# A change to a kernel

A Trainium2 kernel in raw Bass. Each change is traced through the code before it is run; then its result is given, and at the end why.

## The inputs

From the reference program:

~~~python
D_MODEL = 1024
BATCH = 1
SEQ = 256
DEPTH = 2
GRID_W = 64
CTX_LEN = 256
W_CONV = D_MODEL
W_LRU = D_MODEL
W_EVEN = W_CONV + W_LRU
N_LRU_HEADS = 8
LRU_HEAD_DIM = W_LRU // N_LRU_HEADS
CONV_WIDTH = 31
CONV_PAD = (15, 15)
SHORT_CONV_WIDTH = 4
SHORT_CONV_PAD = (2, 1)
LRU_C = 8.0
W_POOL = 2 * D_MODEL
POOL_WINDOWS = (2, 4, 8, 16)
N_POOL_GROUPS = len(POOL_WINDOWS)
POOL_GROUP_DIM = W_POOL // N_POOL_GROUPS
N_EVEN = (DEPTH + 1) // 2
N_ODD = DEPTH // 2
RMS_EPS = 1e-6
LN_EPS = 1e-5
DEPTH_2 = 1
A_HEADS = 4
A_DK = 128
A_DV = 128
A_KW = A_HEADS * A_DK
A_VW = A_HEADS * A_DV
A_CHUNK = 64
B_GROUPS = 4
B_GW = 128
B_W = B_GROUPS * B_GW
B_CHUNK = 2 * GRID_W
D_FF = -(-8 * D_MODEL // (3 * 256)) * 256
N_MOD = 6
EPS = 1e-6
CTX_STATE_COLS = 2 * A_KW + A_VW
IN_COLS = 3 * A_KW + 2 * A_VW + 2 * B_W + 2 * D_MODEL
_drawn_inputs = setup_inputs
def setup_inputs(seed=0):
    out = dict(first_inputs(seed))
    for name, value in second_inputs(seed + 1).items():
        if name != "x":
            out[name + "_2"] = value
    return out
def setup_inputs(seed=0):
    import zlib
    import numpy as np
    out = dict(_drawn_inputs(seed))
    spreads = {}
    factors = {'ev_conv_b': 8.0,
     'ev_ln_g': 5.793,
     'ev_ln_b': 21.59,
     'ev_b_r': 40.606,
     'ev_b_i': 21.451,
     'od_scale': 3.235,
     'ctx_2': 7.93,
     'c_ctx_2': 8.0,
     'b_mod_2': 5.358,
     'g_norm_a_2': 5.222,
     'ln_v_g_2': 8.0,
     'ln_v_b_2': 60.59,
     'b_s_2': 4.482}
    for name, (base, spread) in spreads.items():
        noise = np.random.default_rng([zlib.crc32(name.encode()), seed]).standard_normal(out[name].shape)
        drawn = base * np.exp(spread * noise) if base else spread * noise
        out[name] = __import__('jax').numpy.asarray(drawn.astype(out[name].dtype))
    for name, factor in factors.items():
        out[name] = (out[name] * factor).astype(out[name].dtype)
    return out
~~~

## The kernel

This version passes the check below. Parts that the changes do not touch are left out, as marked.

~~~python
from contextlib import ExitStack
import numpy as np
import concourse.bass as bass
from concourse import mybir
F32 = mybir.dt.float32
F32R = mybir.dt.float32r
I32 = mybir.dt.int32
ALU = mybir.AluOpType
ACT = mybir.ActivationFunctionType
P = 128
D = 1024
T = 256
KT = D // P
# ... lines 14 to 17 left out
GRID_W = 64
# ... lines 19 to 26 left out
FF = 2816
FT = FF // P
# ... lines 29 to 50 left out
ORDER = tiles_in_order()
TILE = {key: n for n, key in enumerate(ORDER)}
# ... lines 53 to 60 left out
        elif name in ("oa", "ob"):
            group = ("oab", t)
        elif name in ("d0", "d1", "d2"):
# ... lines 64 to 102 left out
        self.eng, self.sem, self.n = eng, sem, 0
    def do(self, ins):
        ins.then_inc(self.sem, 1)
        self.n = self.n + 1
        return self.n
    def sync(self, n=None):
        self.eng.wait_ge(self.sem, self.n if n is None else n)
def build(nc, ins, out):
    with ExitStack() as ctx:
        base = nc.sbuf_base + (-nc.sbuf_base) % 32
        def at(name, kib, shape, dt=F32):
            return nc.alloc_sbuf_tensor_at(name, [P] + shape, dt, offset=base + int(kib * 1024))
        def sem(name):
            return ctx.enter_context(nc.semaphore(name))
# ... lines 117 to 133 left out
        W = 94
# ... lines 135 to 138 left out
        def columns(n):
            used[0] += n
            assert used[0] <= 448
            return small[:, used[0] - n:used[0]]
        m0 = [at(f"m0_{k}", kib, [KT, 2 * P]) for k, kib in enumerate((48, 56, W, W + 8, W + 48, W + 56, W + 64, W + 96.25))]
# ... lines 144 to 174 left out
        sq1 = at("sq1", W + 8, [KT, T])
        t1 = at("t1", W + 56, [KT, T])
        dump = at("dump", W + 8, [D])
        PW = GRID_W + 16
        ROWS = T // GRID_W
        opad = at("opad", W + 16, [16, ROWS, PW])
        og = at("og", W + 36, [16, T])
        d_in = at("d_in", W + 52, [16, T])
# ... lines 183 to 188 stand in the diff
        yt = at("yt", W + 16, [4, 2, T])
        ctx2T = at("ctx2T", W, [KT, T])
        sqc = at("sqc", W + 16, [KT, T])
        sqx = at("sqx", W + 68, [KT, T])
        sq2 = at("sq2", W + 24, [KT, T])
# ... lines 194 to 220 left out
        ob = at("ob", W + 20, [HEADS, T])
# ... lines 222 to 225 left out
        ob_hi, ob_lo = at("ob_hi", W + 24, [HEADS, T], F32R), at("ob_lo", W + 28, [HEADS, T], F32R)
        m_hi, m_lo = at("m_hi", W + 60, [KT, T], F32R), at("m_lo", W + 88, [KT, T], F32R)
        mt = at("mt", W + 96.25, [2, 2, 2, T])
        sq4 = at("sq4", W, [KT, T])
        t4 = at("t4", W + 8, [KT, T])
# ... lines 231 to 236 stand in the diff
        xg = at("xg", W + 8, [KT, T])
        ps = [ctx.enter_context(nc.psum_tensor(f"ps{j}", [P, 2 * T], F32)) for j in range(BANKS)]
        px = [ctx.enter_context(nc.psum_tensor(f"px{j}", [P, 2 * T], F32)) for j in range(4)]
        raw_in = [sem(f"raw_in{j}") for j in range(RING)]
        w_hi_ready, w_lo_ready = sem("w_hi_ready"), sem("w_lo_ready")
        tile_done = sem("tile_done")
# ... lines 243 to 253 left out
        y_rounded, y_ready, ff_ready = sem("y_rounded"), sem("y_ready"), sem("ff_ready")
# ... lines 255 to 257 left out
        h_ready = sem("h_ready")
# ... lines 259 to 293 left out
        sg_dve, sg_act, sg_pe = sem("sg_dve"), sem("sg_act"), sem("sg_pe")
        stored = sem("stored")
        x3_ready = sem("x3_ready")
        ln_sq, ln_norm, ln_silu = sem("ln_sq"), sem("ln_norm"), sem("ln_silu")
        dve_step = sem("dve_step")
# ... lines 299 to 304 stand in the diff
        sc2 = [columns(KT), columns(KT)]
        sh2 = [columns(KT), columns(KT)]
        gate2, sc3, sh3, gate3 = columns(KT), columns(KT), columns(KT), columns(KT)
        tots, bls, mids, dec = columns(8), columns(16), columns(16), columns(16)
        lru_z, lru_nz, lru_nz2 = columns(2 * KT), columns(2 * KT), columns(2 * KT)
        lam_t = [columns(2 * KT) for _ in range(4)]
# ... lines 311 to 316 stand in the diff
        block = ctx.enter_context(nc.Block())
        def psum_of(name, t):
            return ps[PLACE[(name, t)][0]]
        def emptied(eng, name, t):
            bank, before = PLACE[(name, t)]
            eng.wait_ge(ps_free[bank], before + 1)
        def free_of(name, t):
            return ps_free[PLACE[(name, t)][0]]
        @block.sync
        def _(sp):
# ... lines 327 to 332 left out
            def weights(first, end):
                for n in range(first, end):
                    if n >= RING:
                        sp.wait_ge(tile_done, n - RING + 1)
# ... lines 337 to 348 left out
            weights(6, TILE[("gb", 4)] + RING)
# ... lines 350 to 352 left out
            weights(TILE[("gb", 4)] + RING, TILE[("og", 0)] + RING)
            sp.dma_start(ctx2T[:], ins["ctx2T"]).then_inc(in_ctx2, 16)
            weights(TILE[("og", 0)] + RING, TILE[("f", 0)] + RING)
# ... lines 356 to 358 left out
            weights(TILE[("f", 0)] + RING, NTILES)
            for n, (first, end) in enumerate(((0, 2), (2, 5), (5, 8))):
# ... lines 361 to 364 left out
        def _(pool):
            def loads(n):
# ... lines 367 to 369 left out
                elif n == 0:
# ... lines 371 to 373 left out
            def shifted_copies(t):
                emptied(pool, "va", t)
                if t >= 2:
                    pool.wait_ge(tile_done, TILE[("cv", t - 2)] + 1)
# ... lines 378 to 382 left out
            def add_up(bufs, signal, ready, n, step=1):
                before = [0] * len(bufs)
                for k in range(1, n):
                    for e, (dst, src) in enumerate(bufs):
                        pool.wait_ge(signal, ready + (step * k + e + 1 if step else 1))
# ... lines 388 to 395 left out
            for g in range(MOD_TILES // MOD_SLOTS):
                if g == 9:
                    pool.wait_ge(tile_done, TILE[("ou", 6)] + 1)
# ... lines 399 to 415 left out
        def _(pe):
# ... lines 417 to 436 left out
            def stats(bank, squares, ready, signal=sq_ready, tiles=KT, step=1):
                for k in range(tiles):
                    pe.wait_ge(signal, ready + step * k + 1)
# ... lines 440 to 442 left out
            def two_chunks(bank, squares, n, ready):
                pe.wait_ge(added, n)
                pe.matmul(bank[:, 0:T], ones, squares[:, 0, :], start=True, stop=False)
                pe.wait_ge(sq_ready, ready)
                pe.matmul(bank[:, 0:T], ones, squares[:, KT - 1, :], start=False, stop=True).then_inc(stat_done, 1)
# ... lines 448 to 456 left out
            def half(name, t, moving, width=T, ready=None, tiles=KT, first=True, last=True):
                w = weights(name, t)
                o = bank_of(name, t) if first else psum_of(name, t)
                for k in range(tiles):
                    if ready is not None:
                        pe.wait_ge(ready[0], ready[1] + k + 1)
                    mm = pe.matmul(o[:, 0:width], w[:, k, :], moving(k), start=(first and k == 0),
                                   stop=(last and k == tiles - 1))
                mm.then_inc(tile_done, 1)
# ... lines 466 to 473 left out
            def thirds(name, t, hi, lo, width=T, ready=None, tiles=KT, first=True, last=True):
                wh, wl = split_weights(name, t)
                o = bank_of(name, t) if first else psum_of(name, t)
                for k in range(tiles):
                    if ready is not None:
                        pe.wait_ge(ready[0], ready[1] + k + 1)
                    mm = three(o[:, 0:width], wh[:, k, :], wl[:, k, :], hi(k), lo(k), first and k == 0,
                               last and k == tiles - 1)
                mm.then_inc(tile_done, 1)
            def side_by_side(tiles, hi, lo, ready, take=True, last=True):
                for k in range(KT):
                    pe.wait_ge(ready[0], ready[1] + k + 1)
                    for name, t in tiles:
                        wh, wl = split_weights(name, t)
                        o = bank_of(name, t) if k == 0 and take else psum_of(name, t)
                        mm = three(o[:, 0:T], wh[:, k, :], wl[:, k, :], hi(k), lo(k), k == 0, last and k == KT - 1)
                        if k == KT - 1:
                            mm.then_inc(tile_done, 1)
            def keep_busy(n, bank=px[1]):
                for _ in range(n):
                    pe.matmul(bank[:, 0:P], ones, ones, start=True, stop=True)
# ... lines 495 to 500 left out
            def xb(t, k):
# ... lines 502 to 504 left out
                if k == KT - 1:
                    mm.then_inc(tile_done, 1)
# ... lines 507 to 529 left out
            def gates(head):
# ... lines 531 to 533 left out
                for b in range(4):
# ... lines 535 to 538 left out
                    mm.then_inc(tile_done if e == 1 and b == 3 else gates_pe, 1)
            def convolve(t):
# ... lines 541 to 547 left out
                mm.then_inc(tile_done, 1)
# ... lines 549 to 587 left out
            yb = (lambda k: yb_hi[:, k, :], lambda k: yb_lo[:, k, :])
            for t in range(4):
                thirds("ya", t, *ya, last=False, ready=(ya_ready, 0) if t == 0 else None)
            for t in range(4):
                thirds("yb", t, *yb, first=False, ready=(yb_ready, 0) if t == 0 else None)
            for t in range(4, KT):
# ... lines 594 to 606 stand in the diff
            for t in range(KT):
                w, o = weights("grp", t), bank_of("grp", t)
                pe.wait_ge(d_ready, t // 2 + 1)
                for e in range(2):
                    for k in range(4):
                        mm = pe.matmul(o[:, e * T:(e + 1) * T], w[:, 4 * e + k, :], d_in[:, 4 * (t // 2) + k, :],
                                       start=(k == 0), stop=(k == 3))
                mm.then_inc(tile_done, 1)
            for t0_ in range(0, KT, 4):
                for t in range(t0_, t0_ + 4):
                    thirds("oa", t, lambda k: y_hi[:, k, :], lambda k: y_lo[:, k, :], last=False,
                           ready=(y_ready, 0) if t == 0 else None)
                for t in range(t0_, t0_ + 4):
                    thirds("ob", t, lambda k: y_hi[:, KT + k, :], lambda k: y_lo[:, KT + k, :], first=False,
                           ready=(y_ready, KT) if t == 0 else None)
            both = ((h2o_hi, h2o_lo), (h2c_hi, h2c_lo))
            for t in range(4):
                wh, wl = split_weights("f", t)
                o = bank_of("f", t)
                for k in range(KT):
                    if t == 0:
                        pe.wait_ge(h_ready, KT + k + 1)
                    three(o[:, T:2 * T], wh[:, k, :], wl[:, k, :], h2c_hi[:, k, :], h2c_lo[:, k, :], k == 0, k == KT - 1)
                if t == 0:
                    two_chunks(px[0], sq2, 4, 4 * KT)
                    two_chunks(px[2], sqc, 4, 4 * KT)
            side_by_side([("f", t) for t in range(4)], lambda k: h2o_hi[:, k, :], lambda k: h2o_lo[:, k, :],
                         (h_ready, 2 * KT), take=False)
            def both_tokens(name, t):
                wh, wl = split_weights(name, t)
                o = bank_of(name, t)
                for s in range(2):
                    hi, lo = both[s]
                    for k in range(KT):
                        mm = three(o[:, s * T:(s + 1) * T], wh[:, k, :], wl[:, k, :], hi[:, k, :], lo[:, k, :], k == 0,
                                   k == KT - 1)
                mm.then_inc(tile_done, 1)
# ... lines 644 to 649 left out
            for s in range(2):
                for n in range(2):
                    for hd in range(HEADS):
                        if s == 0 and n == 0:
                            emptied(pe, "i", hd)
# ... lines 655 to 770 left out
            for t in range(HEADS):
                for name, hi, lo, ready in (("pa", oa_hi, oa_lo, oa_ready), ("pb", ob_hi, ob_lo, ob_ready)):
                    wh, wl = split_weights(name, t)
                    o = bank_of(name, t)
                    pe.wait_ge(ready, 1)
                    for e in range(2):
                        for k in range(4):
                            mm = three(o[:, e * T:(e + 1) * T], wh[:, 4 * e + k, :], wl[:, 4 * e + k, :], hi[:, k, :],
                                       lo[:, k, :], k == 0, k == 3)
                    mm.then_inc(tile_done, 1)
            wh, wl = split_weights("wo", 0)
            o = bank_of("wo", 0)
            for k in range(KT):
                pe.wait_ge(m_ready, k // 2 + 1)
                mm = three(o[:, 0:T], wh[:, k, :], wl[:, k, :], m_hi[:, k, :], m_lo[:, k, :], k == 0, k == KT - 1)
# ... lines 786 to 798 stand in the diff
                    thirds(name, t, lambda k: ff_hi[:, n * KT + k, :], lambda k: ff_lo[:, n * KT + k, :],
                           tiles=min(KT, FT - n * KT), first=(n == 0), last=(n == 2),
                           ready=(ff_ready, n * KT) if t == 0 else None)
            two_chunks(px[0], sq5, 8, 6 * KT)
        @block.scalar
        def _(act):
            S = Steps(act, act_step)
            split = [0]
            def highs(name, t):
                while split[0] < len(HALVED) and HALVED[split[0]] <= TILE[(name, t)]:
                    n = HALVED[split[0]]
                    act.wait_ge(raw_in[n % RING], 16 * (n // RING + 1))
                    if split[0] >= HI_RING:
                        act.wait_ge(tile_done, HALVED[split[0] - HI_RING] + 1)
                    act.activation(w_hi[split[0] % HI_RING][:], raw[n % RING][:], ACT.Copy).then_inc(w_hi_ready, 1)
                    split[0] += 1
            def done(name, t):
                highs(*ORDER[min(TILE[(name, t)] + RING - 2, NTILES - 1)])
                act.wait_ge(tile_done, TILE[(name, t)] + 1)
            def root_table():
                S.do(act.activation(warm, warm, ACT.Sqrt))
            def root_of_mean(stat, t, bank):
                act.wait_ge(stat_done, stat)
                act.activation(t, bank[:, 0:T], ACT.Sqrt, scale=1.0 / D, bias=eps_col).then_inc(sd_ready, 1)
            act.wait_ge(in_cc, 16)
            act.wait_ge(cc_clear, 1)
            act.activation(cc[:, :, 0:2], ccs.rearrange("p (k w) -> p k w", w=2), ACT.Silu).then_inc(cc_ready, 1)
# ... lines 826 to 833 left out
            for n in range(2):
                act.wait_ge(stat_done, n + 1)
                act.activation(t0[:, n, :], px[2 + n][:, 0:T], ACT.Sqrt, scale=1.0 / D, bias=eps_col).then_inc(sd_ready, 1)
            def rows_out(k):
# ... lines 838 to 840 left out
                act.activation(mrow[k % 2][:], px[k % 2][:, 0:2 * P], ACT.Copy).then_inc(mod0_out, 1)
            def first_high(k):
                for n, (src, w) in enumerate(((ctxT, 1), (xs, 0))):
                    act.wait_ge(pre0_ready, 2 * k + n + 1)
                    act.activation(h_hi[:, n, k, :], src[:, k, :], ACT.Identity, bias=modS[:, k, w:w + 1]).then_inc(h0_hi, 1)
            rows_out(0)
            rows_out(1)
            highs("xb", 0)
            for k in range(KT):
# ... lines 850 to 855 left out
                if k in (0, 1, 2):
                    highs("xb", k + 1)
                if k == 5:
                    highs("xb", 4)
            act.wait_ge(in_crow, 16)
            act.activation(c_row[:, 1, :], c_row[:, 1, :], ACT.Silu).then_inc(crow_ready, 1)
            def shifted(count, dst, src, shift):
                for k in range(KT):
                    act.wait_ge(pre_ready, count + k + 1)
                    act.activation(dst[:, k, :], src[:, k, :], ACT.Identity, bias=shift[:, k:k + 1]).then_inc(act_hi, 1)
            for t in range(KT):
                done("xb", t)
                act.activation(xpad[:, t, :, SCONV_LEFT:SCONV_LEFT + T],
                               psum_of("xb", t)[:].rearrange("p (s t) -> p s t", s=2), ACT.Copy) \
                   .then_inc(free_of("xb", t), 1)
# ... lines 871 to 875 left out
                act.activation(stmp[:, t % 4], xpad[:, t, :, 0:T], ACT.Identity, scale=col("ev_sconv_w", t),
                               bias=col("ev_sconv_b", t)).then_inc(tap_ready, 1)
            def vg_out(t):
# ... lines 879 to 881 left out
                act.activation(sg[:, t % 3, :], psum_of("vg", t)[:, 0:T], ACT.Sigmoid).then_inc(free_of("vg", t), 1)
            def conv_out(t):
                done("cv", t)
                act.activation(conv[:, t, :], psum_of("cv", t)[:, 0:T], ACT.Identity,
                               bias=col("ev_conv_b", t)).then_inc(free_of("cv", t), 1)
            def silu_out(name, t, dst):
                done(name, t)
                act.activation(dst[:, t, :], psum_of(name, t)[:, 0:T], ACT.Silu).then_inc(free_of(name, t), 1)
            def ga_out(t):
                done("ga", t)
                act.activation(ga[:, t, :], psum_of("ga", t)[:, 0:T], ACT.Copy).then_inc(free_of("ga", t), 1)
            def sigmoids(head):
# ... lines 894 to 896 left out
                for g in range(4):
                    if head % 2 and g == 3:
                        act.wait_ge(tile_done, TILE[("gate", p)] + 1)
                    else:
                        act.wait_ge(gates_pe, 7 * p + 4 * (head % 2) + g + 1)
                    d, dst, bias = g // 2, (li if g % 2 else lr), ("ev_b_i" if g % 2 else "ev_b_r")
                    act.activation(dst[:, PAIR_BUF[p] + head % 2, d, :], px[g][:, :], ACT.Sigmoid,
                                   bias=col(bias, KT * d + head)).then_inc(gates_out, 1)
            def exps_of(p, between):
                act.wait_ge(lru_cols, 1)
                for head in (2 * p, 2 * p + 1):
                    b = PAIR_BUF[p] + head % 2
                    act.wait_ge(gates_out, 4 * head + 4)
                    for dst, scale in ((la[:, b], lru_nz), (asq[head % 2], lru_nz2)):
                        if dst is not la and head >= 2:
                            act.wait_ge(prod_ready, head - 1)
                        for d in range(2):
                            c = slice(KT * d + head, KT * d + head + 1)
                            act.activation(dst[:, d, :], lr[:, b, d, :], ACT.Exp, scale=scale[:, c]).then_inc(exp_ready, 1)
                    act.wait_ge(exp_ready, 4 * head + 4)
                    for d in range(2):
                        c = slice(KT * d + head, KT * d + head + 1)
                        act.activation(lr[:, b, d, :], lr[:, b, d, :], ACT.Tanh, scale=lru_z[:, c]).then_inc(tanh_ready, 1)
# ... lines 920 to 941 left out
            highs("vg", 6)
# ... lines 943 to 950 left out
            highs("ga", 1)
# ... lines 952 to 961 left out
            highs("ga", 6)
            ga_out(3)
            conv_out(7)
            highs("ga", 7)
            roots(3)
            for k in range(KT):
                emptied(act, "cv", k)
# ... lines 969 to 971 left out
            for t in range(0, KT, 4):
                for n in range(t, t + 4):
                    emptied(act, "ga", n)
                act.activation(ga[:, t:t + 4, :], ga[:, t:t + 4, :], ACT.Silu).then_inc(ga_ready, 1)
            highs("gb", 4)
# ... lines 977 to 983 left out
            highs("gb", 5)
            def conv_silu(part):
                act.wait_ge(ln_norm, part + 1)
                for k in range(4 * part, 4 * part + 4):
                    act.activation(conv[:, k, :], conv[:, k, :], ACT.Silu, scale=col("ev_ln_g", k),
                                   bias=col("ev_ln_b", k)).then_inc(ln_silu, 1)
            def ya_high(part):
                act.wait_ge(ya_raw, part + 1)
                c = slice(4 * part, 4 * part + 4)
                act.activation(ya_hi[:, c, :], conv[:, c, :], ACT.Copy).then_inc(ya_rounded, 1)
            def yb_high(n, first, end):
                act.wait_ge(yb_raw, n)
                act.activation(yb_hi[:, first:end, :], gb[:, first:end, :], ACT.Copy).then_inc(yb_rounded, 1)
# ... lines 997 to 999 left out
            highs("gb", 6)
# ... lines 1001 to 1006 left out
            highs("ya", 3)
            yb_high(3, 5, KT)
            act.wait_ge(in_crow2, 32)
            for n in (0, 2):
                act.activation(c_row[:, n, :], c_row[:, n, :], ACT.Silu).then_inc(crow_ready, 1)
            def squares(name, t, dst):
# ... lines 1013 to 1030 stand in the diff
            for t in range(2 * KT):
                if t == 4:
                    act.wait_ge(in_ctx2, 16)
                    act.wait_ge(d_ready, 4)
                    for k in range(KT):
                        act.activation(sqx[:, k, :], ctx2T[:, k, :], ACT.Square).then_inc(sq_ready, 1)
                done("og", t)
                act.activation(og[:, t, :], psum_of("og", t)[:, 0:T], ACT.Silu).then_inc(free_of("og", t), 1)
            root_table()
            root_of_mean(6, vr[:, 0, :], px[1])
            for t in range(KT):
                done("grp", t)
                emptied(act, "grp", t)
                act.activation(y_hi[:, 2 * t:2 * t + 2, :], yt[:, t % 4], ACT.Copy).then_inc(y_rounded, 1)
            highs("ob", 1)
            shifted(KT, h2c_hi, t2, sh2[1])
            for t in range(KT):
                done("ob", t)
                squares("oa", t, sq2)
                act.activation(sqc[:, t, :], x[:, t, :], ACT.Square, scale=col("final_g", t)).then_inc(sq_ready, 1)
            highs("f", 3)
# ... lines 1052 to 1061 left out
            def i_out(t):
                done("i", t)
                act.activation(V[:, t, :, :], psum_of("i", t)[:].rearrange("p (s t) -> p s t", s=2), ACT.Copy) \
                   .then_inc(free_of("i", t), 1)
            for t in range(2 * HEADS):
                done("f", t)
                act.activation(Lg[:, t // HEADS, t % HEADS, :, :], psum_of("f", t)[:].rearrange("p (s t) -> p s t", s=2),
                               ACT.Sigmoid).then_inc(free_of("f", t), 1)
# ... lines 1070 to 1074 left out
            def exps(d):
                act.wait_ge(hx_dve, 2 * d + 1)
                for hd in range(HEADS):
                    act.activation(Lg[:, d, hd, 1, :], Lg[:, d, hd, 1, :], ACT.Exp, scale=-1.0,
                                   bias=tots[:, HEADS * d + hd:HEADS * d + hd + 1]).then_inc(hx_act, 1)
                act.activation(ki[:], tq[:], ACT.Exp, scale=-1.0).then_inc(hx_act, 1)
# ... lines 1081 to 1084 left out
                highs(*(("ga2", 1) if d else ("u", 0)))
                act.wait_ge(hx_dve, 2 * d + 2)
                act.activation(Lg[:, d, :, 0, :], Lg[:, d, :, 0, :], ACT.Exp).then_inc(hx_act, 1)
            def keys_out(d, s):
                for n in range(2):
                    act.wait_ge(hg_pe, 4 + 10 * d + 3 * s + n + 1)
                    act.activation(kdT[:, 2 * n:2 * n + 2, :, :],
                                   px[n][:].rearrange("p (h t d) -> p h t d", h=2, t=2), ACT.Copy) \
                       .then_inc(hg_act, 1)
            def out_of(name, t, dst, func):
                done(name, t)
                act.activation(dst[:, t, :], psum_of(name, t)[:, 0:T], func).then_inc(free_of(name, t), 1)
            exps(0)
            out_of("q", 0, q, ACT.Copy)
            for n in range(4):
                act.wait_ge(hg_pe, n + 1)
                act.activation(vtok[:, n // 2, n % 2, :, :], px[n][:].rearrange("p (h e) -> p h e", h=HEADS),
                               ACT.Copy).then_inc(hg_act, 1)
            for t in range(1, HEADS):
                out_of("q", t, q, ACT.Copy)
# ... lines 1105 to 1114 left out
            for t in range(HEADS):
                emptied(act, "v", t)
            act.activation(vsq[:], v2[:], ACT.Square).then_inc(sg_act, 1)
            out_of("o", 0, og2, ACT.Silu)
            out_of("o", 1, og2, ACT.Silu)
            act.wait_ge(hg_pe, 14)
            highs("ga2", 0)
# ... lines 1122 to 1124 left out
            highs("ga2", 2)
            out_of("o", 2, og2, ACT.Silu)
            out_of("o", 3, og2, ACT.Silu)
# ... lines 1128 to 1134 left out
            for c in range(2):
                act.wait_ge(sg_pe, 3 + c)
                act.activation(vt[:, c, :, :], px[c][:].rearrange("p (g e) -> p g e", g=HEADS), ACT.Copy) \
# ... lines 1138 to 1146 left out
            out_of("ga2", 7, ga2, ACT.Sigmoid)
            highs("gb2", 3)
            sqrt_of(5, ors[:])
            for t in range(KT):
                out_of("gb2", t, gb2, ACT.Sigmoid)
# ... lines 1152 to 1170 stand in the diff
                done("d2", t)
                squares("d0", t, sq5)
                act.activation(xg[:, t, :], x[:, t, :], ACT.Identity, scale=col("g_final_2", t)).then_inc(xg_ready, 1)
            root_of_mean(10, v4[:, 0, :], px[0])
        @block.vector
        def _(v):
            S = Steps(v, dve_step)
            split = [0]
            def lows(name, t):
                while split[0] < len(HALVED) and HALVED[split[0]] <= TILE[(name, t)]:
                    n = HALVED[split[0]]
                    v.wait_ge(w_hi_ready, split[0] + 1)
                    v.tensor_tensor(w_lo[n % RING][:], raw[n % RING][:], w_hi[split[0] % HI_RING][:].bitcast(F32),
                                    ALU.subtract).then_inc(w_lo_ready, 1)
                    split[0] += 1
            def ahead(name, t, by=4):
                lows(*ORDER[min(TILE[(name, t)] + by, NTILES - 1)])
            def done(name, t):
                ahead(name, t)
                v.wait_ge(tile_done, TILE[(name, t)] + 1)
            def tt_(o, a, b, op):
                return v.tensor_tensor(o, a, b, op)
            def modulate(count, src, rstd, scale, shift, tmp, hi, lo):
                for s in range(KT + 2):
                    if s < KT:
                        v.scalar_tensor_tensor(out=tmp[:, s, :], in0=src[:, s, :], scalar=scale[:, s:s + 1], in1=rstd,
                                               op0=ALU.mult, op1=ALU.mult).then_inc(pre_ready, 1)
                    if s >= 2:
                        k = s - 2
                        v.wait_ge(act_hi, count + k + 1)
                        v.scalar_tensor_tensor(out=lo[:, k, :], in0=tmp[:, k, :], scalar=shift[:, k:k + 1],
                                               in1=hi[:, k, :].bitcast(F32), op0=ALU.add,
                                               op1=ALU.subtract).then_inc(h_ready, 1)
# ... lines 1204 to 1260 left out
            for k in range(KT):
# ... lines 1262 to 1272 left out
                for n, (src, w) in enumerate(((ctxT, 1), (xs, 0))):
                    v.wait_ge(h0_hi, 2 * k + n + 1)
                    v.scalar_tensor_tensor(out=h_lo[:, n, k, :], in0=src[:, k, :], scalar=modS[:, k, w:w + 1],
                                           in1=h_hi[:, n, k, :].bitcast(F32), op0=ALU.add,
                                           op1=ALU.subtract).then_inc(h0_ready, 1)
# ... lines 1278 to 1306 left out
            def gated(t):
                v.wait_ge(tile_done, TILE[("va", t)] + 1)
# ... lines 1309 to 1311 left out
                v.tensor_tensor(upad[:, t % 3, CONV_LEFT:CONV_LEFT + T], psum_of("va", t)[:, 0:T], sg[:, t % 3, :], ALU.mult) \
                 .then_inc(free_of("va", t), 1)
# ... lines 1314 to 1396 left out
            affine_cols(sc1, shift1, col("norm_g", KT, KT), "mod_b", 3 * KT, KT)
# ... lines 1398 to 1405 left out
            v.tensor_tensor(lnt[:, 3, :], lnt[:, 2, :], lnt[:, 1, :], ALU.subtract).then_inc(var_ready, 1)
# ... lines 1407 to 1412 left out
            def to_four(a):
                return a.rearrange("p (n t) -> p n t", n=1).to_broadcast([P, 4, T])
            def normalised(part):
                c = conv[:, four(part), :]
                S.do(tt_(c, c, to_four(lnt[:, 0, :]), ALU.subtract))
# ... lines 1418 to 1424 left out
            def ya_low(part):
                v.wait_ge(ya_rounded, part + 1)
                v.tensor_tensor(ya_lo[:, four(part), :], conv[:, four(part), :], ya_hi[:, four(part), :].bitcast(F32),
                                ALU.subtract).then_inc(ya_ready, 4)
            def yb_product(first, end):
                for k in range(first, end):
                    emptied(v, "gb", k)
                v.tensor_tensor(gb[:, first:end, :], gb[:, first:end, :],
                                xpad[:, first:end, 1, SCONV_LEFT:SCONV_LEFT + T], ALU.mult).then_inc(yb_raw, 1)
            def yb_low(n, first, end):
                v.wait_ge(yb_rounded, n)
                v.tensor_tensor(yb_lo[:, first:end, :], gb[:, first:end, :], yb_hi[:, first:end, :].bitcast(F32),
                                ALU.subtract).then_inc(yb_ready, end - first)
# ... lines 1438 to 1451 left out
            lows("ya", 3)
            yb_product(5, KT)
            yb_low(1, 0, 5)
            lows("yb", 1)
            yb_low(2, 5, KT)
# ... lines 1457 to 1482 stand in the diff
                steps = [2]
                while steps[-1] < w:
                    steps.append(2 * steps[-1])
                for n, size in enumerate(steps):
                    rest = sum(k // 4 for k in steps[n + 1:])
                    lo, hi_ = 8 - rest, 8 + GRID_W + rest
                    back, ahead = (1, 0) if size == 2 else (size // 4, size // 4)
                    S.do(tt_(win[n % 2][:, :, lo:hi_], src[:, :, lo - back:hi_ - back], src[:, :, lo + ahead:hi_ + ahead],
# ... lines 1491 to 1493 left out
                return src[:, :, 8:8 + GRID_W]
            def inner(g):
                return opad[:, 4 * g:4 * g + 4, :, 8:8 + GRID_W].rearrange("p a r c -> p (a r) c")
            def second_mods(g, s, row, dst, t, last):
# ... lines 1498 to 1500 left out
                a = v.scalar_tensor_tensor(out=out_, in0=modw[s][:], scalar=1.0, in1=c_row[:, row, :], op0=ALU.mult,
                                           op1=ALU.mult, accum_out=dst[:, t:t + 1])
# ... lines 1503 to 1506 left out
            v.wait_ge(crow_ready, 3)
            v.wait_ge(in_con2, 16)
            def second_pair(n):
                g, s = 8 + n // MOD_SLOTS, n % MOD_SLOTS
                t = g * MOD_SLOTS + s
# ... lines 1512 to 1517 stand in the diff
                c0 = CON["edges"] + g * 16
                up = con[:, c0:c0 + 16].rearrange("p (a b c) -> p a b c", a=1, b=2).to_broadcast([P, 16, 2, 8])
                border = total.rearrange("p a (b c) -> p a b c", c=8)[:, :, 0::7, :]
                S.do(tt_(border, border, up, ALU.mult))
                S.sync()
                dg = d_in[:, 4 * g:4 * g + 4, :].rearrange("p a (r c) -> p (a r) c", c=GRID_W)
                v.scalar_tensor_tensor(out=dg, in0=total, scalar=1.0 / WINDOWS[g], in1=inner(g), op0=ALU.mult,
                                       op1=ALU.subtract).then_inc(d_ready, 1)
            second_pair(0)
            second_pair(1)
            lows("ou", 5)
            second_pair(2)
            pooled(0)
            lows("ou", 7)
            second_pair(3)
            lows("ou", 9)
            pooled(1)
            lows("ou", 11)
            second_pair(4)
            lows("ou", 14)
# ... lines 1538 to 1541 left out
            for t in range(2 * KT):
                ahead("og", t)
                emptied(v, "og", t)
# ... lines 1545 to 1547 left out
            for t in range(KT + 1):
                if t < KT:
                    done("grp", t)
                    if t >= 4:
                        v.wait_ge(y_ready, 2 * (t - 4) + 2)
                    for e in range(2):
                        emptied(v, "og", 2 * t + e)
                        a = v.scalar_tensor_tensor(
                            out=yt[:, t % 4, e, :], in0=psum_of("grp", t)[:, e * T:(e + 1) * T],
                            scalar=col("od_scale", 2 * t + e), in1=og[:, 2 * t + e, :], op0=ALU.mult, op1=ALU.mult)
                        if e:
                            a.then_inc(free_of("grp", t), 1)
                        else:
                            S.do(a)
                if t >= 1:
                    n = t - 1
                    emptied(v, "grp", n)
                    v.wait_ge(y_rounded, n + 1)
                    v.tensor_tensor(y_lo[:, 2 * n:2 * n + 2, :], yt[:, n % 4], y_hi[:, 2 * n:2 * n + 2, :].bitcast(F32),
                                    ALU.subtract).then_inc(y_ready, 2)
# ... lines 1568 to 1570 left out
            lows("ob", 1)
# ... lines 1572 to 1580 left out
            for t in range(KT):
                add_to_x("ob", t, gate1)
# ... lines 1583 to 1606 left out
            v.tensor_tensor(lb_t[1], g1, lb_t[2], ALU.subtract).then_inc(lb_in, 1)
# ... lines 1608 to 1654 left out
            def decays(d):
# ... lines 1656 to 1666 left out
                v.tensor_tensor(chunks(tq[:]), Lx, wide(mids), ALU.subtract).then_inc(hx_dve, 1)
# ... lines 1668 to 1673 left out
                v.tensor_tensor(Lx, wide(bls), Lx, ALU.subtract).then_inc(hx_dve, 1)
# ... lines 1675 to 1717 left out
            def centre_v():
# ... lines 1719 to 1726 left out
                v.tensor_tensor(lnv[:, 3, :], lnv[:, 2, :], lnv[:, 1, :], ALU.subtract).then_inc(var_ready, 1)
# ... lines 1728 to 1745 left out
            ahead("i", 0)
            scans(0)
            ahead("i", 1)
# ... lines 1749 to 1757 left out
            affine_cols(sc3, sh3, col("g_ffn_2", 0, KT), "b_mod_2", 3 * KT, 7 * KT)
            S.sync()
            def split_of(hi, lo, src):
                S.do(v.tensor_copy(hi[:], src[:]))
                S.sync()
                return tt_(lo[:], src[:], hi[:].bitcast(F32), ALU.subtract)
# ... lines 1764 to 1781 left out
            for hd in range(HEADS):
                emptied(v, "o", hd)
# ... lines 1784 to 1789 left out
            bias = bsr[:].rearrange("p (g c t) -> p g c t", g=HEADS, c=1)
            for n in range(2):
                g = slice(2 * n, 2 * n + 2)
                S.do(tt_(ob[:, g, :].rearrange("p g (c t) -> p g c t", c=2),
                         px[n][:].rearrange("p (g c t) -> p g c t", g=2, c=2),
                         bias[:, g].to_broadcast([P, 2, 2, P]), ALU.add))
            S.sync()
            v.tensor_tensor(ob[:], ob[:], u2[:], ALU.mult).then_inc(sg_dve, 1)
            lows("gb2", 7)
            v.wait_ge(sg_dve, 2)
            split_of(ob_hi, ob_lo, ob).then_inc(ob_ready, 1)
            lows("pb", 0)
            for t in range(HEADS):
                e = t % 2
                for part, (name, gate, gname) in enumerate((("pa", ga2, "ga2"), ("pb", gb2, "gb2"))):
                    done(name, t)
                    emptied(v, gname, 2 * t)
                    emptied(v, gname, 2 * t + 1)
                    if t >= 2:
                        v.wait_ge(m_ready, t - 1)
                    v.tensor_tensor(mt[:, e, part], psum_of(name, t)[:].rearrange("p (n t) -> p n t", n=2),
                                    gate[:, 2 * t:2 * t + 2, :], ALU.mult).then_inc(free_of(name, t), 1)
                emptied(v, "pa", t)
                emptied(v, "pb", t)
                S.do(tt_(mt[:, e, 0], mt[:, e, 0], mt[:, e, 1], ALU.add))
                S.sync()
                mh = m_hi[:, 2 * t:2 * t + 2, :]
                S.do(v.tensor_copy(mh, mt[:, e, 0]))
# ... lines 1818 to 1830 stand in the diff
                fr = ff[:, t % 4, :]
                v.tensor_tensor(fr, psum_of("ub", t)[:, 0:T], sa[:, t % 4, :], ALU.mult).then_inc(free_of("ub", t), 1)
                emptied(v, "ub", t)
                S.do(v.tensor_copy(ff_hi[:, t, :], fr))
                S.sync()
                v.tensor_tensor(ff_lo[:, t, :], fr, ff_hi[:, t, :].bitcast(F32), ALU.subtract).then_inc(ff_ready, 1)
# ... lines 1837 to 1843 left out
            rstd(11, v4[:, 0, :], v4[:, 1, :])
            v.wait_ge(xg_ready, KT)
            for first, end in ((0, 2), (2, 5), (5, 8)):
                by_token = v4[:, 1, :].rearrange("p (n t) -> p n t", n=1).to_broadcast([P, end - first, T])
# ... lines 1848 to 1856 left out
def weight_stream(a):
    tiles = {}
    w = a["ev_w_in"][0]
    for n, name in enumerate(("va", "vg", "ga", "xb", "gb")):
# ... lines 1861 to 1870 left out
    tiles["ya"], tiles["yb"] = halves(w, range(8), 0), halves(w, range(8), 8)
    w = a["od_w_in"][0]
    tiles["ou"], tiles["og"] = halves(w, range(16)), halves(w, range(16, 32))
    tiles["grp"] = np.concatenate([pairs(g) for g in a["od_w_grp"][0]])
    w = a["od_w_out"][0]
    tiles["oa"], tiles["ob"] = halves(w, range(8), 0), halves(w, range(8), 8)
# ... lines 1877 to 1881 left out
    tiles["wo"] = halves(a["w_o_2"][0], range(8))
    w = a["w_up_2"][0]
    tiles["ua"], tiles["ub"] = halves(w, range(FT)), halves(w, range(FT, 2 * FT))
# ... lines 1885 to 1887 left out
def kernel(**inputs):
# ... lines 1889 to 1897 left out
    for w in WINDOWS:
        g = np.arange(GRID_W)
        n = np.minimum(g + w // 2, GRID_W) - np.maximum(g - w // 2, 0)
# ... lines 1901 to 1928 left out
~~~

## The check

Each version is built for the chip and then run in the instruction-level simulator with its race detector on. The run must end, and the outputs must be finite and agree with the reference within bounds. A version can fail by a data race, a semaphore race, a deadlock, NaN or inf, wrong values, a read of memory that it has not written, or a refusal by the build. The simulator fills memory that was never written with NaN and refuses most reads of bytes that still belong to an earlier tile.

## Change 1, to the kernel above

~~~diff
--- before.py
+++ after.py
@@ -183,6 +183,9 @@
         win = [at("win0", W + 68, [16, PW]), at("win1", W + 73, [16, PW])]
         y_hi = at("y_hi", W + 78, [16, T], F32R)
         vr1 = at("vr1", W + 94, [T])
+        TS = T + 2
+        xa_hi, xa_lo = at("xa_hi", W + 77.75, [KT, TS], F32R), at("xa_lo", W + 85.875, [KT, TS], F32R)
+        first1 = at("first1", W + 12, [4, T])
         h1_hi = at("h1_hi", W + 97.25, [KT, T], F32R)
         h1_lo = at("h1_lo", W + 105.25, [KT, T], F32R)
         y_lo = at("y_lo", W + 97.25, [16, T], F32R)
@@ -231,6 +234,8 @@
         h3_hi, h3_lo = at("h3_hi", W + 16, [KT, T], F32R), at("h3_lo", W + 24, [KT, T], F32R)
         ff_hi, ff_lo = at("ff_hi", W + 32, [FT, T], F32R), at("ff_lo", W + 54, [FT, T], F32R)
         v4 = at("v4", W + 76, [2, T])
+        xb_hi, xb_lo = at("xb_hi", W + 32, [KT, TS], F32R), at("xb_lo", W + 40.125, [KT, TS], F32R)
+        first3 = at("first3", W + 4, [4, T])
         sa = at("sa", W + 78, [4, T])
         ff = at("ff", W + 82, [4, T])
         sq5 = at("sq5", W, [KT, T])
@@ -299,6 +304,7 @@
         act_step = sem("act_step")
         out_done = sem("out_done")
         xg_ready = sem("xg_ready")
+        xa_rounded, xa_ready, first_out = sem("xa_rounded"), sem("xa_ready"), sem("first_out")
         modA = columns(2 * KT).rearrange("p (k w) -> p k w", w=2)
         modS = columns(2 * KT).rearrange("p (k w) -> p k w", w=2)
         gate0 = columns(KT)
@@ -311,6 +317,7 @@
         ccs = columns(2 * KT)
         warm, eps_col = columns(1), columns(1)
         sc1, gate1 = columns(KT), columns(KT)
+        sums1, sums3 = columns(4), columns(4)
         shift1 = columns(KT)
         lb_t = [columns(2 * HEADS) for _ in range(3)]
         lb, oml, noml = (columns(2 * HEADS) for _ in range(3))
@@ -594,13 +601,13 @@
                 thirds("ya", t, *ya, last=False)
             for t in range(4, KT):
                 thirds("yb", t, *yb, first=False)
-            keep_busy(4)
-            two_chunks(px[0], sq1, 1, KT)
-            keep_busy(14)
             h1 = (lambda k: h1_hi[:, k, :], lambda k: h1_lo[:, k, :])
-            side_by_side([("ou", t) for t in range(4)], *h1, (h_ready, 0))
+            for t in range(4):
+                thirds("ou", t, lambda k: xa_hi[:, k, :], lambda k: xa_lo[:, k, :], TS, (xa_ready, 1) if t == 0 else None)
+                if t == 0:
+                    two_chunks(px[0], sq1, 1, KT)
             for t in range(4, 2 * KT):
-                thirds("ou", t, *h1)
+                thirds("ou", t, *h1, ready=(h_ready, 0) if t == 4 else None)
             for t in range(2 * KT):
                 thirds("og", t, *h1)
             two_chunks(px[1], sqx, 2, 2 * KT)
@@ -786,13 +793,14 @@
             mm.then_inc(tile_done, 1)
             for t in range(1, KT):
                 thirds("wo", t, lambda k: m_hi[:, k, :], lambda k: m_lo[:, k, :])
-            keep_busy(4)
-            two_chunks(px[0], sq4, 7, 5 * KT)
-            keep_busy(14)
             h3 = (lambda k: h3_hi[:, k, :], lambda k: h3_lo[:, k, :])
-            side_by_side([("ua", 0), ("ub", 0), ("ua", 1), ("ub", 1)], *h3, (h_ready, 3 * KT))
+            for name, t in (("ua", 0), ("ub", 0), ("ua", 1), ("ub", 1)):
+                thirds(name, t, lambda k: xb_hi[:, k, :], lambda k: xb_lo[:, k, :], TS,
+                       (xa_ready, KT + 2) if (name, t) == ("ua", 0) else None)
+                if (name, t) == ("ua", 0):
+                    two_chunks(px[0], sq4, 7, 5 * KT)
             for t in range(2, FT):
-                thirds("ua", t, *h3)
+                thirds("ua", t, *h3, ready=(h_ready, 3 * KT) if t == 2 else None)
                 thirds("ub", t, *h3)
             for t in range(KT):
                 for n, name in enumerate(("d0", "d1", "d2")):
@@ -1013,18 +1021,28 @@
                 emptied(act, name, t)
                 act.activation(dst[:, t, :], x[:, t, :], ACT.Square).then_inc(sq_ready, 1)
             root_table()
+            def scaled_high(t, dst, scale):
+                act.activation(dst[:, t, 0:T], x[:, t, :], ACT.Identity, scale=scale[:, t:t + 1]).then_inc(xa_rounded, 1)
+            def shift_high(dst, shift):
+                act.activation(dst[:, :, T:TS], shift.rearrange("p (k a) -> p k a", a=1).to_broadcast([P, KT, 2]), ACT.Copy) \
+                   .then_inc(xa_rounded, 1)
+            shift_high(xa_hi, shift1)
             for t in range(KT):
                 done("yb", t)
+                emptied(act, "yb", t)
+                scaled_high(t, xa_hi, sc1)
                 squares("yb", t, sq1)
+            highs("ou", 4)
             root_of_mean(5, vr1[:], px[0])
             shifted(0, h1_hi, t1, shift1)
             act.wait_ge(pads_ready, 1)
             highs("ou", 5)
-            for t in range(2 * KT):
-                if t < 4:
-                    act.wait_ge(tile_done, TILE[("ou", t)] + 1)
-                else:
-                    done("ou", t)
+            for t in range(4):
+                emptied(act, "ou", t)
+                act.activation(opad[:, t, :, 8:8 + GRID_W], first1[:, t, :].rearrange("p (r c) -> p r c", c=GRID_W),
+                               ACT.Identity, bias=sums1[:, t:t + 1]).then_inc(first_out, 1)
+            for t in range(4, 2 * KT):
+                done("ou", t)
                 act.activation(opad[:, t, :, 8:8 + GRID_W],
                                psum_of("ou", t)[:, 0:T].rearrange("p (r c) -> p r c", c=GRID_W), ACT.Copy) \
                    .then_inc(free_of("ou", t), 1)
@@ -1152,19 +1170,22 @@
             for t in range(HEADS):
                 done("pb", t)
             root_table()
+            shift_high(xb_hi, sh3)
             for t in range(KT):
                 done("wo", t)
+                emptied(act, "wo", t)
+                scaled_high(t, xb_hi, sc3)
                 squares("wo", t, sq4)
+            highs("ua", 2)
             root_of_mean(9, v4[:, 0, :], px[0])
             shifted(3 * KT, h3_hi, t4, sh3)
-            highs("ub", 2)
-            for t in range(FT):
-                if t < 2:
-                    act.wait_ge(tile_done, TILE[("ua", t)] + 1)
-                else:
-                    done("ua", t)
+            for t in range(2):
+                emptied(act, "ua", t)
+                act.activation(sa[:, t, :], first3[:, 2 * t, :], ACT.Silu, bias=sums3[:, 2 * t:2 * t + 1]).then_inc(first_out, 1)
+            for t in range(2, FT):
+                done("ua", t)
                 if t >= 4:
-                    emptied(act, "ub", t - 4)
+                    act.wait_ge(ff_ready, t - 3)
                 act.activation(sa[:, t % 4, :], psum_of("ua", t)[:, 0:T], ACT.Silu).then_inc(free_of("ua", t), 1)
             root_table()
             for t in range(KT):
@@ -1457,26 +1478,48 @@
             lows("yb", 3)
             mod_tiles(6, 1)
             def add_to_x(name, t, gate):
-                if t < KT - 1 or name == "ob":
+                if name in ("yb", "wo"):
+                    ahead(name, t, 2)
+                elif t < KT - 1 or name == "ob":
                     ahead(name, t)
                 v.wait_ge(tile_done, TILE[(name, t)] + 1)
                 xt = x[:, t, :]
                 v.scalar_tensor_tensor(out=xt, in0=psum_of(name, t)[:, 0:T], scalar=gate[:, t:t + 1],
                                        in1=xt, op0=ALU.mult, op1=ALU.add).then_inc(free_of(name, t), 1)
+            def scaled_low(n, t, hi, lo, scale):
+                v.wait_ge(xa_rounded, n + 1)
+                v.scalar_tensor_tensor(out=lo[:, t, 0:T], in0=x[:, t, :], scalar=scale[:, t:t + 1],
+                                       in1=hi[:, t, 0:T].bitcast(F32), op0=ALU.mult, op1=ALU.subtract).then_inc(xa_ready, 1)
+            def shift_low(n, hi, lo, shift):
+                v.wait_ge(xa_rounded, n + 1)
+                v.tensor_tensor(lo[:, :, T:TS], shift.rearrange("p (k a) -> p k a", a=1).to_broadcast([P, KT, 2]),
+                                hi[:, :, T:TS].bitcast(F32), ALU.subtract).then_inc(xa_ready, 1)
+            def with_root(name, t, dst, total, root):
+                v.wait_ge(tile_done, TILE[(name, t)] + 1)
+                S.do(v.tensor_copy(total, psum_of(name, t)[:, T:T + 1]))
+                S.sync()
+                v.tensor_tensor(dst, psum_of(name, t)[:, 0:T], root, ALU.mult).then_inc(free_of(name, t), 1)
+            shift_low(0, xa_hi, xa_lo, shift1)
             for t in range(KT):
                 add_to_x("yb", t, gate0)
                 if t < 4:
                     mod_tiles(7, 1, t, 1)
+                emptied(v, "yb", t)
+                scaled_low(1 + t, t, xa_hi, xa_lo, sc1)
             def rstd(n, t, dst):
                 v.wait_ge(sd_ready, n)
                 S.do(v.reciprocal(dst, t))
                 S.sync()
-            lows("ou", 3)
+            lows("ou", 2)
             S.do(v.memset(opad[:, :, :, 0:8], 0.0))
             v.memset(opad[:, :, :, 8 + GRID_W:PW], 0.0).then_inc(pads_ready, 1)
+            lows("ou", 4)
             rstd(4, vr1[:], vr1[:])
+            with_root("ou", 0, first1[:, 0, :], sums1[:, 0:1], vr1[:])
             modulate(0, x, vr1[:], sc1, shift1, t1, h1_hi, h1_lo)
             v.wait_ge(pads_ready, 1)
+            for t in range(1, 4):
+                with_root("ou", t, first1[:, t, :], sums1[:, t:t + 1], vr1[:])
             def window(g):
                 src = opad[:, 4 * g:4 * g + 4, :, :].rearrange("p a r c -> p (a r) c")
                 w = WINDOWS[g]
@@ -1512,6 +1555,8 @@
                 second_mods(g, s, 2, mod_c, t - 4 * KT, False)
                 second_mods(g, s, 0, mod, t, True)
             def pooled(g):
+                if g == 0:
+                    v.wait_ge(first_out, 4)
                 for t in range(4 * g, 4 * g + 4):
                     emptied(v, "ou", t)
                 total = window(g)
@@ -1818,13 +1863,34 @@
                 S.sync()
                 v.tensor_tensor(m_lo[:, 2 * t:2 * t + 2, :], mt[:, e, 0], mh.bitcast(F32), ALU.subtract).then_inc(m_ready, 1)
             v.wait_ge(x3_ready, KT)
+            shift_low(KT + 1, xb_hi, xb_lo, sh3)
             for t in range(KT):
                 add_to_x("wo", t, gate2)
-            lows("ub", 1)
+                emptied(v, "wo", t)
+                scaled_low(KT + 2 + t, t, xb_hi, xb_lo, sc3)
+            lows("ua", 2)
             rstd(10, v4[:, 0, :], v4[:, 1, :])
+            firsts = (("ua", 0), ("ub", 0), ("ua", 1), ("ub", 1))
+            for n, (name, t) in enumerate(firsts[:1]):
+                with_root(name, t, first3[:, n, :], sums3[:, n:n + 1], v4[:, 1, :])
             modulate(3 * KT, x, v4[:, 1, :], sc3, sh3, t4, h3_hi, h3_lo)
+            for n, (name, t) in enumerate(firsts[1:], 1):
+                with_root(name, t, first3[:, n, :], sums3[:, n:n + 1], v4[:, 1, :])
             lows("ub", 2)
-            for t in range(FT):
+            def first_gated(t):
+                v.wait_ge(first_out, 5 + t)
+                S.sync()
+                S.do(v.scalar_tensor_tensor(out=ff[:, t, :], in0=first3[:, 2 * t + 1, :], scalar=sums3[:, 2 * t + 1:2 * t + 2],
+                                            in1=sa[:, t, :], op0=ALU.add, op1=ALU.mult))
+                S.sync()
+                S.do(v.tensor_copy(ff_hi[:, t, :], ff[:, t, :]))
+                S.sync()
+                v.tensor_tensor(ff_lo[:, t, :], ff[:, t, :], ff_hi[:, t, :].bitcast(F32), ALU.subtract).then_inc(ff_ready, 1)
+            for t in range(2):
+                ahead("ua", t)
+                emptied(v, "ub", t)
+                first_gated(t)
+            for t in range(2, FT):
                 ahead("ua", t)
                 emptied(v, "ua", t)
                 done("ub", t)
~~~

### Trace

1. Diff in order.
- SBUF: `xa_hi`, `xa_lo`, `first1`, `xb_hi`, `xb_lo`, `first3`; `TS` = 258.
- Semaphores `xa_rounded`, `xa_ready`, `first_out`; `sums1`, `sums3` (8 columns).
- PE: `ou` 0..3 and the first four `ua`/`ub` tiles read scaled, unnormalised x at width 258; statistics follow the first tile; `keep_busy` goes.
- ACT: `shift_high`, `scaled_high`, new loops for `opad` 0..3 and `sa` 0..1; the `sa` reuse wait changes.
- DVE: `scaled_low`, `shift_low`, `with_root`, `first_gated`; look-ahead 2 for `yb`/`wo`; `pooled(0)` waits `first_out`.

2. Algebra. The old product was W·(x·sc·root + shift). The new one gives W·(x·sc) in columns 0..255 and W·shift in 256 and 257. `with_root` copies column T to `total` and multiplies the rest by the root. ACT adds `sums1` as bias for `ou`, and Silu takes `sums3` as bias for `ua`; `first_gated` adds the `ub` sum before multiplying by `sa`. The root varies by token along the free axis and is equal on all partitions, so the factoring holds. `first3` slots 0,1,2,3 are ua0, ub0, ua1, ub1; ACT reads 2t and DVE 2t+1, which match.

3. Addresses. `xa_hi` is 8·258·4 = 8256 bytes, W+77.75 to W+85.8125; `xa_lo` W+85.875 to W+93.9375, below `vr1` at W+94. `win1` ends at W+78, so 0.25 KiB overlaps `xa_hi`. Could a window overwrite operands still read? `window(0)` runs on DVE after all `with_root` calls, the last of which waits `tile_done` of ou 3. PE has then finished with `xa`. `y_hi` also overlaps, but ACT writes it after `done("grp", t)`, later still.

4. `first1`, W+12 to W+16, is `sq1` chunks 4..7. PE reads chunk 7 in `two_chunks`, after waiting `added` for the summing. `first1` is written after `sd_ready`, hence after `stat_done` 5, so those reads are over. `dump` ends at W+12 and `second_pair` cannot touch `first1`. `first3` lies likewise in `sq4`, behind `stat_done` 9; `sq5` reuses it only after the `d2` tiles, which need `ff_ready`.

5. `xb_hi` is W+32 to W+40.0625 and `xb_lo` W+40.125 to W+48.1875, inside `ff_hi` (W+32 to W+54). Does `first_gated(0)` overwrite `xb` while ub1 reads it? The `emptied` wait before it names only ub 0, but the DVE stream has already passed `with_root("ub", 1)`, whose `tile_done` wait covers the last reader. No overlap in time. `h3` (W+16 to W+32) and `m_hi` (W+60) are clear of it.

6. Earlier tenants of W+77.75..94 and W+32..48 are mostly declared in lines left out. ACT's `shift_high(xb_hi, sh3)` waits only for pb 3's matmul, not for the DVE's `gb2` read; where `gb2` sits is not printed. No fault can be charged on that.

7. Counts, first half. `shift_high` gives `xa_rounded` 1; `scaled_high(t)` gives t+2. `shift_low(0)` waits 1; `scaled_low(1 + t)` waits t+2. `xa_ready` reaches 9; PE waits 1+k+1, that is 2..9, so the shift columns are included. Second half: shift gives 10 and `shift_low(KT+1)` waits 10; t=0 gives 11 and `scaled_low(KT+2)` waits 11; t=7 waits 18. PE waits 10+k+1 = 11..18. `first_out` is 4 after `ou`; `first_gated` waits 5 and 6.

8. Sources of `shift_high`. Does ACT read `shift1` before DVE wrote it? ACT has passed `yb_high(3, 5, KT)`, waiting `yb_raw` 3, whose product is issued well after `affine_cols(sc1, shift1, ...)`, with `normalised` between them. The inside of `affine_cols` is left out. `sh3` has a printed `S.sync()` after it and precedes `ob_ready`, on which pb depends. x is read after `emptied(act, name, t)`, which the DVE add increments at completion.

9. Interlock at yb 7. DVE adds, then waits `scaled_high(7)`; ACT first executes `done("yb", 7)`, whose `highs` look RING−2 tiles ahead. Could `highs` wait for ou 0, which now needs `scaled_high(7)`? The former code also needed `squares("yb", 7)` after that call before any ou tile could finish, so its passing fixes HI_RING ≥ RING−2 here; the waited tile is at most yb 7. DVE's `lows` two ahead gives ou 1 and needs nothing later.

10. `highs("ou", 4)` precedes the root. Even if it waited for an early ou tile, ou 0..3 need only `xa_ready`, weights, and the PE's `two_chunks`, whose squares ACT has issued. DVE's `lows("ou", 2)` then `lows("ou", 4)` supply low halves in order. No cycle.

11. Banks. ou 4 needs ou 0's bank, freed by `with_root("ou", 0)` before `modulate`; 5..7 need the later calls, and `modulate` needs only ACT's `shifted`. PE at ou 4 waits `h_ready` 1..8. For ua 2 it waits 25..32. Each tile is freed once: the old ACT increments for ou 0..3 and ua 0..1 are removed, and `first_gated` adds none. Rows of 258 fp32 fit a 512-fp32 bank; `with_root` takes one PSUM input, which the Trainium skill's PSUM page allows VectorE.

12. Removed waits. `pooled(0)` formerly learnt from `emptied` that `opad` was written; now `emptied` is DVE's own, and `v.wait_ge(first_out, 4)` replaces it. ACT's `pads_ready` wait stays before the loop. For `sa` reuse, t=4 waits `ff_ready` 1 and t=5 waits 2, each after the reader of that slot; t=21 waits 18. DVE iteration t−4 needs nothing from ACT's t-th Silu, since ACT's `done` runs `highs` before that wait. `keep_busy` carried no wait.

13. Same-engine reads. `with_root` syncs after the copy; `first_gated` begins with `S.sync()`, and syncs between product, copy and subtraction. Its `first3` input is complete by `emptied(v, "ub", t)`. `sums3` was synced earlier.

14. Columns: printed allocations come to 370 of 448 with the eight new ones, and lines left out may add more; the total cannot be formed.

15. Weighing. Riskiest is `ff_hi` over `xb`, closed by `with_root("ub", 1)`'s `tile_done` wait, next to the yb 7 interlock. Counts, banks and algebra hold. The residue is hidden tenants and columns. The forecast is a pass.

Verdict before the run: it passes the check (chance of passing: 79 in 100).

### Result

The version passed the check. It also gave the right result on a Trainium2 chip.

## Why change 1 passed

A near version deadlocked:

~~~text
DeadlockException: Deadlock detected!
simulate(): machine quiescent with 15 timeline(s) still parked — deadlock:
  Core 0: DVE waits for ACT, ACT waits for DVE.
  Core 0: DVE is stuck at I-11729 (TensorTensor, kernel.py:1204): w_hi_ready (Sem106) is 168 and must be >= 169. ACT I-9838 (Activation, kernel.py:821) would add 1, but comes 9 instructions afte
~~~

From that version to this one:

~~~diff
--- before.py
+++ after.py
@@ -1177,7 +1177,7 @@
                 scaled_high(t, xb_hi, sc3)
                 squares("wo", t, sq4)
+            highs("ua", 2)
             root_of_mean(9, v4[:, 0, :], px[0])
             shifted(3 * KT, h3_hi, t4, sh3)
-            highs("ua", 2)
             for t in range(2):
                 emptied(act, "ua", t)
~~~

The place that decides is the meeting of ACT and DVE before `modulate(3 * KT, ...)`, in the second half of the change. DVE runs `lows("ua", 2)` before `rstd(10, ...)` and `modulate(3 * KT, ...)`. Each `lows` step waits `w_hi_ready`, which only ACT's `highs` increments. ACT's `shifted(3 * KT, h3_hi, t4, sh3)` in turn waits `pre_ready`, which only that `modulate` adds. So ACT must issue the high halves through ua 2 before it enters those waits. `highs("ua", 2)` ahead of `root_of_mean(9, ...)` does that.

The near version put the same call after `shifted`. Its message fits: DVE's TensorTensor, the subtraction in `lows`, finds `w_hi_ready` at 168 and needs 169, while the ACT Activation that would add 1 comes 9 instructions after the point where ACT stands. The message also says that ACT waits for DVE. That fits the first shift, whose `pre_ready` DVE adds; the root's `stat_done` is added by PE. The message is cut off before naming ACT's own instruction.

The rule comes from the code and the message: each engine's stream is taken in order, so a producer placed behind a wait for something that its consumer's engine issues only after using that product never runs. The first half has the same pairing: `highs("ou", 4)` before the root, `lows("ou", 4)` before `rstd(4, ...)`.

The trace in hindsight. The forecast was right. Step 10 closed the decisive kind of risk, but only for `highs("ou", 4)`; the second-half twin, `highs("ua", 2)` against `lows("ua", 2)`, where the near version stopped, was never run by hand. The final step's riskiest place, `ff_hi` over `xb`, is really closed, but it is not where the near version broke. Recounts agree: 8256 bytes per buffer, `xa_ready` waits 2..9 and 11..18, `h_ready` 25..32, 370 printed columns. Steps 6 and 14 rested on left-out lines, as did part of step 8 (`affine_cols`), while step 9 inferred `HI_RING` ≥ `RING` − 2 from the earlier pass. The result settles those doubts for this schedule: no hidden tenant collided and the columns fitted.

To carry over. When a change makes one engine prepare weights further ahead before a handshake, check for every such handshake that the other engine issues its share of the same tiles before its own wait on that handshake.
